# A change to a kernel

A Trainium2 kernel in raw Bass. Each change is traced through the code before it is run; then its result is given, and at the end why.

## The inputs

From the reference program:

~~~python
D_MODEL = 2048
BATCH = 1
SEQ = 256
DEPTH = 1
HEAD_DIM = 128
A_HEADS = 12
DILATED_PATTERNS = ((128, 1), (512, 4), (2048, 16))
B_HEADS = 8
M_HEADS = 4
M_HEAD_DIM = 256
MEM_LEN = 256
A_WIDTH = A_HEADS * HEAD_DIM
B_WIDTH = B_HEADS * HEAD_DIM
M_WIDTH = M_HEADS * M_HEAD_DIM
N_BRANCH = 3
BLK = 128
REL_BUCKETS = 32
REL_MAX_DIST = 2048
EPS = 1e-6
IN_WIDTHS = (A_WIDTH, A_WIDTH, A_WIDTH, A_WIDTH,
             B_WIDTH, B_WIDTH, B_WIDTH, B_WIDTH, B_HEADS,
             M_WIDTH, M_WIDTH, N_BRANCH * D_MODEL)
IN_COLS = 4 * A_WIDTH + 4 * B_WIDTH + B_HEADS + 2 * M_WIDTH + N_BRANCH * D_MODEL
kernel_name = "hybrid_gated_dilated_fox_memory_block"
_drawn_inputs = setup_inputs
def setup_inputs(seed: int = 0) -> dict:
    key = jax.random.key(seed)
    ks = jax.random.split(key, 20)
    f32 = jnp.float32
    def gain(k, shape):
        return 1.0 + 0.02 * jax.random.normal(k, shape, f32)
    return {
        "x": jax.random.normal(ks[0], (BATCH, SEQ, D_MODEL), f32),
        "mem": jax.random.normal(ks[1], (BATCH, MEM_LEN, D_MODEL), f32),
        "norm_g": gain(ks[2], (DEPTH, D_MODEL)),
        "mem_norm_g": gain(ks[3], (DEPTH, D_MODEL)),
        "w_in": jax.random.normal(ks[4], (DEPTH, D_MODEL, IN_COLS), f32) * D_MODEL ** -0.5,
        "b_forget": jnp.linspace(2.0, 6.0, B_HEADS, dtype=f32)[None]
                    + 0.1 * jax.random.normal(ks[5], (DEPTH, B_HEADS), f32),
        "b_gate": 0.02 * jax.random.normal(ks[6], (DEPTH, N_BRANCH, D_MODEL), f32),
        "rel_bias": 0.1 * jax.random.normal(ks[7], (REL_BUCKETS, A_HEADS), f32),
        "q_norm_a": gain(ks[8], (DEPTH, HEAD_DIM)),
        "k_norm_a": gain(ks[9], (DEPTH, HEAD_DIM)),
        "q_norm_b": gain(ks[10], (DEPTH, HEAD_DIM)),
        "k_norm_b": gain(ks[11], (DEPTH, HEAD_DIM)),
        "q_norm_m": gain(ks[12], (DEPTH, M_HEAD_DIM)),
        "k_norm_m": gain(ks[13], (DEPTH, M_HEAD_DIM)),
        "w_mem_kv": jax.random.normal(ks[14], (DEPTH, D_MODEL, 2 * M_WIDTH), f32) * D_MODEL ** -0.5,
        "w_proj_a": jax.random.normal(ks[15], (DEPTH, A_WIDTH, D_MODEL), f32) * A_WIDTH ** -0.5,
        "w_proj_b": jax.random.normal(ks[16], (DEPTH, B_WIDTH, D_MODEL), f32) * B_WIDTH ** -0.5,
        "w_proj_m": jax.random.normal(ks[17], (DEPTH, M_WIDTH, D_MODEL), f32) * M_WIDTH ** -0.5,
        "w_out": jax.random.normal(ks[18], (DEPTH, D_MODEL, D_MODEL), f32) * D_MODEL ** -0.5,
    }
def setup_inputs(seed=0):
    import zlib
    import numpy as np
    out = dict(_drawn_inputs(seed))
    spreads = {}
    factors = {'norm_g': 8.0,
     'mem_norm_g': 8.0,
     'b_gate': 8.0,
     'rel_bias': 8.0,
     'q_norm_a': 8.0,
     'k_norm_a': 8.0,
     'q_norm_b': 8.0,
     'k_norm_b': 8.0,
     'q_norm_m': 8.0,
     'k_norm_m': 8.0}
    for name, (base, spread) in spreads.items():
        noise = np.random.default_rng([zlib.crc32(name.encode()), seed]).standard_normal(out[name].shape)
        drawn = base * np.exp(spread * noise) if base else spread * noise
        out[name] = __import__('jax').numpy.asarray(drawn.astype(out[name].dtype))
    for name, factor in factors.items():
        out[name] = (out[name] * factor).astype(out[name].dtype)
    return out
~~~

## The kernel

This version passes the check below. Parts that the changes do not touch are left out, as marked.

~~~python
import math
import numpy as np
import concourse.bass as bass
from concourse import mybir
from concourse.alu_op_type import AluOpType as ALU
F32 = mybir.dt.float32
F32R = mybir.dt.float32r
ACT = mybir.ActivationFunctionType
AX = mybir.AxisListType
P = 128
D = 2048
S = 256
TT = S // P
KT = D // P
CW = 512
A_HEADS, B_HEADS, M_HEADS, HD, MD = 12, 8, 4, 128, 256
# ... lines 17 to 23 left out
LK = 4
X_COLS = (0, 256, 512, 1024, 1536, 2048)
U_X = (None, None, 1, 3, 5)
U_SUMX = ((4, 0, 1024), (6, 1024, 512), (7, 1536, 512)), ((3, 0, 1024), (5, 1024, 512), (7, 1536, 512))
UK = 2
RING = 4
CU = KT // UK
BODY_U = 4 * CU
PROJ_K = (MW // P, AW // P, BW // P)
MERGE_U = 3 * CU + sum(PROJ_K) // UK
M_GROUPS = MW // CW
A_GROUPS = AW // CW
B_GROUPS = BW // CW
AB_GROUPS = A_GROUPS + B_GROUPS
GROUPS = M_GROUPS + AB_GROUPS
# ... lines 39 to 51 stand in the diff
U_TURN = (15, 23)
U_SCALE = 22
U_BIAS = 28
# ... lines 55 to 57 left out
U_PROBT = 9
U_PCOPY = 14
# ... lines 60 to 71 left out
def fixed(n, value):
    return isinstance(n, int) and n == value
def hybrid_block(nc, x, mem, norm_g, mem_norm_g, w_in, b_forget, b_gate, rel_bias,
# ... lines 75 to 78 left out
    hT = [sb("hT_hi", [P, KT, S], F32R), sb("hT_lo", [P, KT, S], F32R)]
    mT = [sb("mT_hi", [P, KT, S], F32R), sb("mT_lo", [P, KT, S], F32R)]
    ozT = [sb("ozT_hi", [P, sum(PROJ_K), S], F32R), sb("ozT_lo", [P, sum(PROJ_K), S], F32R)]
    raw = sb("w_raw", [P, RING, LK, CW])
    whi = sb("w_hi", [P, RING, UK, CW], F32R)
    wlo = sb("w_lo", [P, RING, UK, CW], F32R)
    group = sb("group", [P, 8 * 1024])
    def part(at, n):
        return group[:, at:at + n]
# ... lines 88 to 92 left out
    probs = part(5120, 4 * SEG).rearrange("p (h c) -> p h c", h=4)
    probs_m = part(5120, 1024).rearrange("p (h t c) -> p h t c", h=2, t=TT)
    bias = part(5120 + 4 * SEG, 4 * SEG).rearrange("p (h c) -> p h c", h=4)
    squares32 = part(5120 + 4 * SEG, 1024)
# ... lines 97 to 109 stand in the diff
    res = [r.rearrange("p (t c) -> p t c", t=TT) for r in res]
    cst = sb("cst", [P, P + S + S])
    ident = cst[:, 0:P]
    tri = cst[:, P:P + S]
    causal = cst[:, P + S:P + 2 * S]
    oh = sb("oh", [33, SEG])
    rel = sb("rel", [33, A_HEADS])
    dvec = oh[0:A_HEADS, :]
    gains = sb("gains", [P, 8])
# ... lines 119 to 127 stand in the diff
    half = sb("half", [P, 8])
    gx = sb("gx", [P, KT])
    gm = sb("gm", [P, KT])
# ... lines 131 to 133 left out
    rsx = sb("rsx", [P, 4])
# ... lines 135 to 144 left out
    crow_dram = nc.dram_tensor("forget_sums", (B_HEADS, S), F32, kind="Internal").ap()
    bias_dram = nc.dram_tensor("bias_tiles", (AB_GROUPS, P, 4, SEG), F32, kind="Internal").ap()
    turn_dram = [nc.dram_tensor(f"turned_{n}", (P, 4, 256), F32, kind="Internal").ap() for n in ("q", "k", "oz")]
    prob_dram = {k: nc.dram_tensor("turned_probs_" + k, (P, 4, n * 32), F32, kind="Internal").ap()
                 for k, n in prob_blocks.items()}
# ... lines 150 to 159 stand in the diff
    hi_done, lo_done, unit_used = sem("hi_done"), sem("lo_done"), sem("unit_used")
# ... lines 161 to 167 stand in the diff
    m_turned, m_out, m_in = sem("m_turned"), sem("m_out"), sem("m_in")
    squares, sums, means, roots = sem("squares"), sem("sums"), sem("means"), sem("roots")
    turned, turn_out = sem("turned"), sem("turn_out")
    prob_turned, prob_out, prob_in = sem("prob_turned"), sem("prob_out"), sem("prob_in")
    qT_in, kT_in, q_scaled = sem("qT_in"), sem("kT_in"), sem("q_scaled")
    z_tanh, gains_set = sem("z_tanh"), sem("gains_set")
    bias_in, bias_out, forget_out = sem("bias_in"), sem("bias_out"), sem("forget_out")
    gb_in, gate_tanh = sem("gb_in"), sem("gate_tanh")
# ... lines 176 to 184 stand in the diff
    x_c = x.rearrange("b (t p) d -> (b p) t d", p=P)
    w_in_v = w_in.rearrange("l (k p) n -> (l p) k n", p=P)
# ... lines 187 to 191 left out
    def body_chunks(kind, b):
        if kind == "m":
            return [(w_in_v[:, :, M0:], b * CW), (w_kv_v, b * CW), (w_kv_v[:, :, MW:], b * CW),
                    (w_in_v[:, :, M0 + MW:], b * CW)]
# ... lines 196 to 214 stand in the diff
                    for k in range(0, tiles, LK):
                        slot = i % RING
                        if i >= RING:
# ... lines 218 to 237 stand in the diff
                        if before is None and i == 4:
                            mem_half(1)
                            sp.dma_start(cst[:, P:], consts[:, P:]).then_inc(cst_in, 16)
                        if beside is not None:
                            beside(i)
                        i += 1
            def spread(dram, tile, signal):
                for i in range(4):
                    rows = slice(32 * i, 32 * i + 32)
                    sp.dma_start(dram[:, i].rearrange("(j p) n -> p j n", j=4),
                                 tile[rows].rearrange("p (j n) -> p j n", j=4)).then_inc(signal, 16)
            def gather(tile, dram, signal):
                sp.dma_start(tile, dram.rearrange("p i n -> p (i n)")).then_inc(signal, 16)
            def turn_write(norm, w):
                sp.wait_ge(turned, norm + 1)
# ... lines 253 to 261 left out
            def prob_turn(kind, a, i):
                if i == L_PROBT:
                    sp.wait_ge(prob_turned, a + 1)
                    spread(prob_dram[kind], prob_squares[kind], prob_out)
                if i == L_PROBT + 1:
                    sp.wait_ge(prob_out, 64 * a + 64)
                    gather(prob_squares[kind], prob_dram[kind], prob_in)
# ... lines 269 to 306 left out
            def merge(n, first, u0, before):
                c = (n - first) * CW
                views = [(w_in_v[:, :, G0 + i * D:], KT) for i in (2, 0, 1)]
# ... lines 310 to 315 stand in the diff
                loads([(w[:, :, first * CW:], c, tiles) for w, tiles in views], u0, before, beside)
            m0 = GROUPS * BODY_U
            merge(0, 0, m0, 2 * CU)
            with sp.Fori(1, NCH) as n:
# ... lines 320 to 322 left out
        def _(pool):
            pool.memset(half[:], -0.5).then_inc(pre["half"], 1)
            pool.wait_ge(pre["half"], 1)
            pool.memset(rel[32:33, :], 1.0).then_inc(pre["rel"], 1)
            pool.wait_ge(pre["rel"], 1)
            pool.wait_ge(pre["meanx"], 1)
            pool.tensor_tensor(rsx[:, 0:2], msx[:, 0:2], half[:, 0:2], ALU.pow).then_inc(pre["rootx"], 1)
            for i in range(2 * M_GROUPS):
                pool.wait_ge(means, i + 1)
                pool.tensor_tensor(rs[:, 0:4], ms[:, 0:4], half[:, 0:4], ALU.pow).then_inc(roots, 1)
                if i == 0:
                    pool.wait_ge(pre["meanm"], 1)
                    pool.wait_ge(pre["rootx"], 1)
                    pool.tensor_tensor(rsx[:, 2:4], msx[:, 2:4], half[:, 0:2], ALU.pow).then_inc(pre["rootm"], 1)
            with pool.Fori(2 * M_GROUPS, 2 * GROUPS) as i:
                pool.wait_ge(means, i + 1)
                pool.tensor_tensor(rs[:], ms[:], half[:], ALU.pow).then_inc(roots, 1)
        @block.scalar
        def _(act):
# ... lines 342 to 349 stand in the diff
                    act.wait_ge(unit_used, u0 + s - RING + 1)
                elif not fixed(u0, 0):
# ... lines 352 to 359 stand in the diff
                for i, (g, w) in enumerate(((q_norm_a, 1), (k_norm_a, 1), (q_norm_b, 1), (k_norm_b, 1),
                                            (q_norm_m, 2), (k_norm_m, 2))):
                    col = i if w == 1 else 4 + 2 * (i - 4)
                    act.dma_start(gains[:, col:col + w], g.rearrange("l (h p) -> p (l h)", p=P))\
                       .then_inc(small_in, 16)
            act.dma_start(rel[0:32, :], rel_bias).then_inc(small_in, 16)
            act.dma_start(oh[:], onehot).then_inc(small_in, 16)
            act.dma_start(bf[:], b_forget.to_broadcast([P, B_HEADS])).then_inc(small_in, 16)
            def tokens_hi(j):
                act.wait_ge(pre["gx"], 1)
# ... lines 370 to 377 stand in the diff
                act.dma_start(bias_dram[g, :, :, d0:d0 + n].rearrange("p h c -> h p c"), src).then_inc(bias_out, 16)
            def beside_first(s):
                for i, (u, c0, n) in enumerate(U_SUMX[0]):
                    if s == u:
# ... lines 382 to 389 stand in the diff
                if s == 1:
                    with nc.allow_non_contiguous_dma(reason="eight columns, once"):
                        act.dma_start(wf[:], w_in_v[:, :, F0:F0 + B_HEADS]).then_inc(wf_in, 16)
                for r in range(2):
                    for j in range(4):
                        if s == 8 + 3 * r + j // 2:
                            act.wait_ge(pre["mTp"], 4 * r + j + 1)
                            for i in range(2):
                                k = 8 * r + 2 * j + i
                                o = act.activation(mT[0][:, k], side[j][:, i * S:(i + 1) * S], ACT.Copy,
                                                   scale=gm[:, k:k + 1])
                            o.then_inc(pre["mT_hi"], 1)
                if s == 9:
                    act.wait_ge(wf_in, 16)
                    act.activation(wf_hi, wf[:], ACT.Copy).then_inc(pre["wf_hi"], 1)
                if s == 17:
                    act.wait_ge(pre["vneg"], 1)
# ... lines 407 to 422 left out
                if s in U_CROW:
                    i = U_CROW.index(s)
                    act.wait_ge(*((turn_out, 64 * 2) if i else (pre["crow_out"], 16)))
                    rows = crow_dram[4 * i:4 * i + 4].rearrange("(o h) c -> o h c", o=1)
# ... lines 427 to 450 left out
            def scale_q(kind, g):
# ... lines 452 to 460 left out
                if kind == "m":
                    for i in range(2):
                        o = act.activation(blocks[:, i::2], landed[:, i::2], ACT.Copy,
                                           scale=gq[:, AB_GROUPS + i:AB_GROUPS + i + 1])
# ... lines 465 to 486 left out
            def split_oz(k0, a, t):
                act.wait_ge(oz_in, 16 * a + 16)
                act.wait_ge(pre["fb"], 1)
                dst = ozT[0][:, bass.ds(k0, 4), t * P:(t + 1) * P].rearrange("p b (i s) -> p b i s", i=4)
                act.activation(dst, oz_landed[:, t], ACT.Copy).then_inc(oz_hi, 1)
            def attention(kind, a, k0, s):
                if s in U_PROBS:
                    exps(kind, a, U_PROBS.index(s))
                if s in U_SPLIT:
                    split_oz(k0, a, U_SPLIT.index(s))
            def body(kind, g, b, lc, attn):
                u0 = g * BODY_U
# ... lines 499 to 539 left out
            def merged_split(n, t):
                act.wait_ge(m_in, 16 * n + 16)
                act.wait_ge(unit_used, M_GROUPS * BODY_U)
                dst = mT[0][:, bass.ds(4 * n, 4), t * P:(t + 1) * P].rearrange("p b (i s) -> p b i s", i=4)
# ... lines 544 to 579 left out
            u0 = m0 + NCH * MERGE_U
            act.wait_ge(chunk_taken, 2 * (4 * GROUPS + 6 * NCH - 1))
            for n in range(NCH):
                act.dma_start(res[n], x_c[:, :, n * CW:(n + 1) * CW]).then_inc(res_in, 16)
            for s in range(NCH * CU):
# ... lines 585 to 587 left out
                if s >= CU and s % CU == 5:
                    n = s // CU - 1
                    act.wait_ge(chunk_taken, 2 * (4 * GROUPS + 6 * NCH + n + 1))
                    act.dma_start(out_v[:, :, n * CW:(n + 1) * CW], res[n]).then_inc(out_sem, 16)
            for t in range(TT):
                act.wait_ge(chunk_taken, 2 * (4 * GROUPS + 6 * NCH + NCH - 1) + t + 1)
                act.dma_start(out_v[:, t, (NCH - 1) * CW:], res[NCH - 1][:, t]).then_inc(out_sem, 16)
            act.wait_ge(out_sem, 16 * (NCH + 1))
# ... lines 596 to 601 stand in the diff
            def chain(name, n, ins):
                ins.then_inc(pre[name], 1)
                dve.wait_ge(pre[name], n)
            def token_squares(i, c0, n):
                dve.wait_ge(pre["xT"], (c0 + n) // 256)
                xr = x_sb[:, 1, c0:c0 + n]
                dve.tensor_tensor_reduce(out=xr, in0=xr, in1=xr, scale=1.0, scalar=0.0, op0=ALU.mult,
# ... lines 609 to 618 stand in the diff
                heads, dim = (4, HD) if kind == "ab" else (2, MD)
                dve.wait_ge(squares, 2 * norm + 2)
# ... lines 621 to 625 left out
            def normalise(kind, norm, w, t):
# ... lines 627 to 632 left out
                dve.scalar_tensor_tensor(qn[:, t].rearrange("p (h d) -> p h d", d=dim),
                                         acc[w][t][:].rearrange("p (h d) -> p h d", d=dim), rsx[:, x:x + 1], r,
                                         ALU.mult, ALU.mult).then_inc(chunk_taken, 1)
# ... lines 636 to 651 left out
            def logits(kind, a, step):
                dve.wait_ge(scores_done, 2 * a + step + 1)
# ... lines 654 to 658 left out
                dve.wait_ge(pv_done, 2 * a)
                dve.wait_ge(oz_out, 64 * a)
                dve.memset(spare[:, step:step + 1], 0.0)
                for h in (2 * step, 2 * step + 1):
                    for i, c0, n in ((2 * h, 0, 2 * P), (2 * h + 1, 2 * P, P)):
                        o = dve.tensor_tensor_reduce(out=probs[:, h, c0:c0 + n], in0=side[h][:, c0:c0 + n],
                                                     in1=bias[:, h, c0:c0 + n], scale=1.0, scalar=3e38,
                                                     op0=ALU.add, op1=ALU.min, accum_out=rmin[:, i:i + 1])
                o.then_inc(logits_done, 1)
            def turn_probs(kind, a):
# ... lines 669 to 674 stand in the diff
                dve.wait_ge(prob_in, 16 * a + 16)
# ... lines 676 to 689 stand in the diff
                dve.reciprocal(inv[:, 0:n], den[:, 0:n]).then_inc(inv_done, 1)
                dve.wait_ge(inv_done, a + 1)
# ... lines 692 to 695 left out
            def gate_output(kind, a, step):
                dve.wait_ge(pv_done, 2 * a + step + 1)
                dve.wait_ge(rden_done, a + 1)
                dve.wait_ge(chunk_taken, 8 * a + 8)
                for j in range(2):
                    for t in range(TT):
                        if kind == "m":
                            if j:
                                continue
                            i, c0, n, ps = 2 * step + t, step * MD, MD, side[step][:, t * MD:(t + 1) * MD]
                        else:
                            h = 2 * step + j
                            i, c0, n = 2 * h + 1 - t, h * HD, HD
# ... lines 709 to 717 left out
                              silz.rearrange("p t (b j s) -> p (t b) j s", b=4, j=4)).then_inc(oz_turned, 1)
            def split_oz(k0, a, t):
# ... lines 720 to 735 stand in the diff
                if s == U_OZT:
                    turn_oz(a)
                if s in U_SPLIT:
                    split_oz(k0, a, U_SPLIT.index(s))
            def forget_bias(i):
# ... lines 741 to 745 left out
                o.then_inc(pre["fbias"], 1)
                dve.wait_ge(pre["fbias"], 2 * i + 1)
# ... lines 748 to 751 left out
                o.then_inc(pre["fbias"], 1)
            def beside_first(s):
# ... lines 754 to 756 left out
                if s == 8:
                    dve.wait_ge(pre["sumx0"], 3)
                    dve.wait_ge(pre["sumx1"], 3)
                    dve.reduce_sum(ssx[:, 0:2], sqx[:], AX.X).then_inc(pre["sumx"], 1)
                    dve.wait_ge(pre["sumx"], 1)
                    dve.tensor_scalar(msx[:, 0:2], ssx[:, 0:2], 1.0 / D, EPS, ALU.mult, ALU.add)\
                       .then_inc(pre["meanx"], 1)
                    dve.wait_ge(small_in, 16 * 9)
                    for i in range(AB_GROUPS):
                        c = 0 if i < A_GROUPS else 2
                        dve.scalar_tensor_tensor(gq[:, i:i + 1], gains[:, c:c + 1], -HD ** -0.5,
# ... lines 768 to 774 stand in the diff
                if s == 13:
                    dve.wait_ge(pre["rootx"], 1)
                    dve.tensor_scalar(hrx[:], rsx[:, 0:2], 0.5, None, ALU.mult).then_inc(pre["halfx"], 1)
                if s == 9:
                    dve.wait_ge(pre["wf_hi"], 1)
                    dve.tensor_tensor(wf_lo, wf[:], wf_hi.bitcast(F32), ALU.subtract).then_inc(pre["wf_lo"], 1)
                for r in range(2):
                    for j in range(4):
                        if s == 8 + 3 * r + j // 2:
                            dve.wait_ge(pre["mT_hi"], 4 * r + j + 1)
                            for i in range(2):
                                k = 8 * r + 2 * j + i
                                o = dve.scalar_tensor_tensor(mT[1][:, k], side[j][:, i * S:(i + 1) * S],
                                                             gm[:, k:k + 1], mT[0][:, k].bitcast(F32),
                                                             ALU.mult, ALU.subtract)
# ... lines 790 to 801 stand in the diff
                if s == 18:
                    dve.wait_ge(pre["e"], 1)
                    dve.tensor_scalar(ls[4][:], ls[3][:], 1.0, None, ALU.add).then_inc(pre["u"], 1)
                if s == 20:
                    dve.wait_ge(pre["ln"], 1)
                    chain("log1p", 1, dve.tensor_scalar(ls[1][:], ls[4][:], -1.0, None, ALU.add))
                    chain("log1p", 2, dve.tensor_tensor(ls[2][:], ls[3][:], ls[1][:], ALU.subtract))
                    chain("log1p", 3, dve.reciprocal(ls[6][:], ls[4][:]))
                    chain("log1p", 4, dve.tensor_tensor(ls[1][:], ls[2][:], ls[6][:], ALU.mult))
                    chain("log1p", 5, dve.tensor_tensor(ls[2][:], ls[1][:], ls[5][:], ALU.add))
                    chain("log1p", 6, dve.tensor_scalar(ls[6][:], ls[0][:], 0.0, None, ALU.min))
                    chain("log1p", 7, dve.tensor_tensor(ls[7][:], ls[6][:], ls[2][:], ALU.subtract))
                    dve.tensor_copy(ls[3][:], ls[7][:]).then_inc(pre["lf"], 1)
                if s == 23:
                    dve.wait_ge(pre["ccol"], 1)
                    dve.tensor_copy(ccol[:].rearrange("p t h -> p (t h)"), side[0][:, 0:TT * B_HEADS])\
                       .then_inc(pre["ccol_sb"], 1)
                    dve.tensor_copy(cT, side[1][0:B_HEADS, 0:S]).then_inc(pre["crow_sb"], 1)
# ... lines 820 to 825 left out
            def body(kind, g, attn, b=None):
                u0 = g * BODY_U
# ... lines 828 to 862 left out
            dve.tensor_copy(gm[:], acc[0][1][:, KT:2 * KT]).then_inc(pre["gx"], 1)
# ... lines 864 to 869 left out
            c0 = 4 * GROUPS
# ... lines 871 to 883 left out
            def merged_split(n, t):
                dve.wait_ge(m_hi, 2 * n + t + 1)
                hi, lo = (o[:, bass.ds(4 * n, 4), t * P:(t + 1) * P].rearrange("p b (i s) -> p b i s", i=4) for o in mT)
                dve.tensor_tensor(lo, oz_landed[:, t], hi.bitcast(F32), ALU.subtract).then_inc(m_lo, 1)
            def last_split(n, bank):
                dve.wait_ge(m_hi, 2 * n + bank + 1)
                tiles = slice(4 * n + 2 * bank, 4 * n + 2 * bank + 2)
                dve.tensor_tensor(mT[1][:, tiles], side[bank][:].rearrange("p (k s) -> p k s", k=2),
                                  mT[0][:, tiles].bitcast(F32), ALU.subtract).then_inc(m_lo, 1)
            def merge(n, attn):
                u0, c = m0 + n * MERGE_U, c0 + 6 * n
                for s in range(MERGE_U):
                    lo(u0, s)
                    if attn:
# ... lines 898 to 904 stand in the diff
                        if s == U_MERGEDT:
                            turn_merged(n - 1)
                        if s in U_MERGED_SPLIT:
                            merged_split(n - 1, U_MERGED_SPLIT.index(s))
                    for i in range(3):
                        for t in range(TT):
                            if s == 8 * i + 10 + t:
                                dve.wait_ge(unit_used, u0 + (i + 1) * CU)
                                dve.wait_ge(gb_in, 48 * n + 48)
                                if attn:
                                    dve.wait_ge(scores_done if i < 2 else pv_done, 2 * GROUPS)
# ... lines 916 to 939 left out
            u0 = m0 + NCH * MERGE_U
# ... lines 941 to 960 left out
        def _(pe):
            def passes(s, x_pair, k, j, t, banks, first, last):
                tok = slice(t * P, (t + 1) * P)
                hi, lo = x_pair[0][:, k + j, tok], x_pair[1][:, k + j, tok]
                pe.matmul(banks[t][:], hi, whi[:, s % RING, j], start=first and j == 0, stop=False)
# ... lines 966 to 973 stand in the diff
                        o = passes(s, x_pair, k, j, t, banks, first, last)
                o.then_inc(unit_used, 1)
            def chunk_free(c):
                pe.wait_ge(chunk_taken, 2 * c - 2)
            def transposes(banks, src, done):
                for blk in range(4):
                    for t in range(TT):
                        c0 = (blk % 2) * S + t * P
# ... lines 982 to 984 left out
            def scores(kind, a, step):
                pe.wait_ge(q_scaled, a + 1)
                pe.wait_ge(kT_in, 16 * a + 16)
                if fixed(a, 0):
                    pe.wait_ge(pre["crow_sb"], 1)
                else:
                    pe.wait_ge(oz_done, 2 * a)
                if kind == "m":
                    for t in range(TT):
                        for i in range(2):
                            o = pe.matmul(side[step][:, t * S:(t + 1) * S], qT[:, t, 2 * step + i],
                                          kT[:, :, 2 * step + i], start=i == 0, stop=i == 1)
                else:
                    for h in (2 * step, 2 * step + 1):
# ... lines 999 to 1016 stand in the diff
                bank = side[step]
                if kind == "m":
# ... lines 1019 to 1022 left out
                else:
                    for j in range(2):
                        h = 2 * step + j
                        cols = slice(h * HD, (h + 1) * HD)
                        pe.matmul(bank[:, j * S + P:(j + 1) * S], probs[:, h, 0:P], v_sb[:, 0, cols],
                                  start=True, stop=False)
                        pe.matmul(bank[:, j * S + P:(j + 1) * S], probs[:, h, P:2 * P], v_sb[:, 1, cols],
                                  start=False, stop=True)
# ... lines 1031 to 1042 stand in the diff
            def tokens_T(b):
                pe.wait_ge(x_in[b], 16)
                for j in range(X_COLS[b] // 256, X_COLS[b + 1] // 256):
                    if j >= 6:
                        pe.wait_ge(pre["x_lo"], 2 * (j - 5))
# ... lines 1048 to 1055 stand in the diff
                    pe.transpose(acc[0][0][:, 0:P], ident, ident)
            pe.wait_ge(ident_in, 16)
            keep_clock(4)
# ... lines 1059 to 1068 stand in the diff
                if s in (7, 10):
                    r = (7, 10).index(s)
                    pe.wait_ge(mem_in[r], 16)
                    pe.wait_ge(*((pre["mT_lo"], 4) if r else (pre["x_lo"], KT)))
                    for k in range(8 * r, 8 * r + 8):
                        bank = side[(k % 8) // 2]
                        for t in range(TT):
                            c0 = (k % 2) * S + t * P
                            o = pe.transpose(bank[:, c0:c0 + P], mem_sb[:, t, k * P:(k + 1) * P], ident)
                        if k % 2:
                            o.then_inc(pre["mTp"], 1)
                if s == 12:
# ... lines 1081 to 1090 stand in the diff
                    pe.wait_ge(pre["rel"], 1)
                    pe.matmul(side[2][0:A_HEADS, 0:SEG], rel[:], oh[:], start=True, stop=True)\
                      .then_inc(pre["dvec"], 1)
# ... lines 1094 to 1101 stand in the diff
                    pe.wait_ge(cst_in, 16)
                    pe.wait_ge(pre["lf"], 1)
                    pe.matmul(side[0][:, 0:B_HEADS], tri[:, 0:P], ls[7][:, 0], start=True, stop=True)
# ... lines 1105 to 1107 left out
                    pe.matmul(side[1][0:B_HEADS, P:S], ls[7][:, 1], tri[:, 0:P], start=False, stop=True)\
                      .then_inc(pre["ccol"], 1)
            def body(kind, g, attn):
                u0 = g * BODY_U
# ... lines 1112 to 1131 left out
            c0 = 4 * GROUPS
            def merge(n, attn):
                u0, c = m0 + n * MERGE_U, c0 + 6 * n
                s = 0
                chunks = [(hT, 0, KT)] * 3 + [(ozT, OZ_M, PROJ_K[0]), (ozT, OZ_A, PROJ_K[1]), (ozT, OZ_B, PROJ_K[2])]
                for w, (pair, k0, tiles) in enumerate(chunks):
# ... lines 1138 to 1144 stand in the diff
                        s += 1
            merge(0, ("ab", GROUPS - 1, OZ_A + 4 * (AB_GROUPS - 1)))
            with pe.Fori(1, NCH) as n:
                merge(n, None)
            u0, c = m0 + NCH * MERGE_U, c0 + 6 * NCH
# ... lines 1150 to 1201 left out
~~~

## The check

Each version is built for the chip and then run in the instruction-level simulator with its race detector on. The run must end, and the outputs must be finite and agree with the reference within bounds. A version can fail by a data race, a semaphore race, a deadlock, NaN or inf, wrong values, a read of memory that it has not written, or a refusal by the build. The simulator fills memory that was never written with NaN and refuses most reads of bytes that still belong to an earlier tile.

## Change 1, to the kernel above

~~~diff
--- before.py
+++ after.py
@@ -39,13 +39,11 @@
 NCH = D // CW
 OZ_M, OZ_A, OZ_B = 0, PROJ_K[0], PROJ_K[0] + PROJ_K[1]
 SEG = 3 * P
-S_SCORES = (0, 1)
-S_PROBT = (9, 10)
+S_SCORES = 1
 S_PV = 14
 U_Z = (2, 3)
 U_LOGITS = (3, 5)
 U_PROBS = (4, 6)
-U_COPY = (12, 13)
 U_OZ = (17, 18)
 U_SQ = (10, 18)
 U_NORM = (13, 21)
@@ -97,13 +95,16 @@
     prob_blocks = {"m": 4 * TT, "ab": 4 * 3}
     prob_flat = {k: part(5120, n * P) for k, n in prob_blocks.items()}
     prob_squares = {k: part(5120 + 4 * SEG, n * P) for k, n in prob_blocks.items()}
+    prob_blocks["last"], prob_flat["last"], prob_squares["last"] = 4 * 3, prob_flat["ab"], part(0, 4 * SEG)
     oz_squares = part(5120, 1024)
     oz_landed = part(3 * 1024, 1024).rearrange("p (i t b s) -> p t b i s", i=4, t=TT, b=4)
+    gx_rows, gm_rows = part(0, P)[0:KT], part(P, P)[0:KT]
+    x_sb = part(2 * D, 2 * D).rearrange("p (t d) -> p t d", t=TT)
     mem_sb = part(0, 2 * D).rearrange("p (t c) -> p t c", t=TT)
     waste = part(3 * D, D)
-    fbT = part(5120, S)[0:B_HEADS]
+    fbT = part(5120, S)[0:2 * B_HEADS]
     cT = part(5120, S)[0:B_HEADS]
-    gates = [part(1024 * i, 1024).rearrange("p (t c) -> p t c", t=TT) for i in range(3)]
+    gates = [part(at, 1024).rearrange("p (t c) -> p t c", t=TT) for at in (4096, 1024, 2048)]
     merged, product = silz, qn
     gate_b = part(5120 + 4 * SEG, 3 * CW).rearrange("p (i c) -> p i c", i=3)
     res = [part(0, 1024), part(1024, 1024), part(5120, 1024), part(5120 + 4 * SEG, 1024)]
@@ -119,9 +120,8 @@
     gq = sb("gq", [P, AB_GROUPS + 2])
     gcur = sb("gcur", [P, 1])
     wf = sb("wf", [P, KT, B_HEADS])
-    gx_rows, gm_rows = part(0, P)[0:KT], part(P, P)[0:KT]
-    x_sb = part(2 * D, 2 * D).rearrange("p (t d) -> p t d", t=TT)
-    wf_hi, wf_lo = (o[:, 0, 0:KT * B_HEADS].rearrange("p (k h) -> p k h", k=KT) for o in ozT)
+    wf_both = ozT[0][:, 0, 0:KT * 2 * B_HEADS].rearrange("p (k h) -> p k h", k=KT)
+    wf_hi, wf_lo = wf_both[:, :, 0:B_HEADS], wf_both[:, :, B_HEADS:]
     bf = sb("bf", [P, B_HEADS])
     ls = [sb(f"ls{i}", [P, TT, B_HEADS]) for i in range(8)]
     ccol = sb("ccol", [P, TT, B_HEADS])
@@ -150,10 +150,12 @@
     acc = [[nc.alloc_psum_tensor(f"acc{c}{t}", [P, CW], F32) for t in range(TT)] for c in range(2)]
     side = [nc.alloc_psum_tensor(f"side{i}", [P, CW], F32) for i in range(4)]
     x_banks = side + acc[1] + side[0:2]
+    def x_bank(k):
+        return (acc[1][0] if k == 1 else x_banks[k // 2])[:, k % 2 * S:k % 2 * S + S]
     sem = nc.alloc_semaphore
     load_in = [sem(f"load_in{i}") for i in range(RING)]
     x_in = [sem(f"x_in{i}") for i in range(len(U_X))]
-    first_half_in = [sem(f"first_half_in{i}") for i in range(2)]
+    first_tile_in, first_half_in = [sem(f"first_tile_in{i}") for i in range(UK)], sem("first_half_in")
     g_in, mem_in = sem("g_in"), [sem(f"mem_in{i}") for i in range(2)]
     ident_in, cst_in = sem("ident_in"), sem("cst_in")
     small_in, wf_in = sem("small_in"), sem("wf_in")
@@ -161,7 +163,7 @@
     tail_done = sem("tail_done")
     chunk_taken = sem("chunk_taken")
     scores_done, logits_done, probs_done = sem("scores_done"), sem("logits_done"), sem("probs_done")
-    probT_done, probT_copied, pv_done = sem("probT_done"), sem("probT_copied"), sem("pv_done")
+    probT_copied, pv_done = sem("probT_copied"), sem("pv_done")
     inv_done, rden_done, oz_done = sem("inv_done"), sem("rden_done"), sem("oz_done")
     oz_turned, oz_out, oz_in = sem("oz_turned"), sem("oz_out"), sem("oz_in")
     oz_hi, oz_lo = sem("oz_hi"), sem("oz_lo")
@@ -176,9 +178,9 @@
     mixed, mergedT_done, m_hi, m_lo = sem("mixed"), sem("mergedT_done"), sem("m_hi"), sem("m_lo")
     res_in, out_sem = sem("res_in"), sem("out_sem")
     pre = {n: sem("pre_" + n) for n in (
-        "half rel gains gxT gx sumx0 sumx1 sumx meanx rootx halfx xT x_hi x_lo wf_hi wf_lo dvec dvec_sb dvec_out "
+        "half rel gains gxT gx sumx0 sumx1 sumx meanx rootx halfx xT x_hi x_lo wf_hi wf_lo dvec dvec_sb dvec_out w_hi w_lo "
         "summ meanm rootm mTp mT_hi mT_lo "
-        "fbT fbT_sb fb v0 v1 vneg e u ln log1p lf ccol ccol_sb crow_sb crow_out crow_in0 crow_in1 fbias").split()}
+        "fbT fbT_sb fb vb v0 v1 vneg e u ln log1p lf ccol ccol_sb crow_sb crow_out crow_in0 crow_in1 fbias").split()}
     x_v = x.rearrange("b (t p) d -> (b p) t d", p=P)
     mem_v = mem.rearrange("b (t p) d -> (b p) t d", p=P)
     out_v = out.rearrange("b (t p) d -> (b p) t d", p=P)
@@ -196,19 +198,21 @@
         if kind == "a":
             return [(w_in_v[:, :, i * AW:], b * CW) for i in range(4)]
         return [(w_in_v[:, :, B0 + i * BW - A_GROUPS * CW:], b * CW) for i in range(4)]
+    def x_cols(b):
+        return slice(X_COLS[b], X_COLS[b + 1])
     block = nc.Block()
     with block as block:
         @block.sync
         def _(sp):
             sp.dma_start(ident, consts[:, 0:P]).then_inc(ident_in, 16)
+            sp.dma_start(gx_rows, norm_g.rearrange("l (k p) -> (l k) p", p=P)).then_inc(g_in, 16)
             def load(view, col, k, slot):
                 sp.dma_start(raw[:, slot], view[:, k:k + LK, bass.ds(col, CW)]).then_inc(load_in[slot], 16)
             def mem_half(i):
                 cols = slice(i * D // 2, (i + 1) * D // 2)
                 sp.dma_start(mem_sb[:, :, cols], mem_v[:, :, cols]).then_inc(mem_in[i], 16)
-            def x_block(b):
-                cols = slice(X_COLS[b], X_COLS[b + 1])
-                sp.dma_start(x_sb[:, :, cols], x_v[:, :, cols]).then_inc(x_in[b], 16)
+            def sp_x(b):
+                sp.dma_start(x_sb[:, :, x_cols(b)], x_v[:, :, x_cols(b)]).then_inc(x_in[b], 16)
             def loads(chunks, u0, before, beside=None):
                 i = 0
                 for view, col, tiles in chunks:
@@ -218,20 +222,22 @@
                             sp.wait_ge(lo_done, u0 + 2 * (i - RING) + 2)
                         elif before is not None:
                             sp.wait_ge(lo_done, u0 + 2 * (last_use(slot, before) - before) + 2)
-                        if before is None and i < 2:
-                            for b in range(2):
-                                tiles_b = slice(UK * b, UK * b + UK)
-                                sp.dma_start(raw[:, slot, tiles_b], view[:, k:k + LK][:, tiles_b, bass.ds(col, CW)])\
-                                  .then_inc((first_half_in[i], load_in[slot])[b], 16)
-                                if i == 0 and b == 0:
-                                    x_block(0)
-                                    x_block(1)
-                                elif b:
-                                    x_block(i + 2)
+                        if before is None and i == 0:
+                            for j in range(UK):
+                                sp.dma_start(raw[:, 0, j], view[:, j, bass.ds(col, CW)]).then_inc(first_tile_in[j], 16)
+                            sp_x(1)
+                            sp.dma_start(raw[:, 0, UK:], view[:, UK:LK, bass.ds(col, CW)]).then_inc(load_in[0], 16)
+                            sp_x(2)
+                        elif before is None and i == 1:
+                            sp.dma_start(raw[:, 1, 0:UK], view[:, k:k + UK, bass.ds(col, CW)])\
+                              .then_inc(first_half_in, 16)
+                            sp.dma_start(raw[:, 1, UK:], view[:, k + UK:k + LK, bass.ds(col, CW)])\
+                              .then_inc(load_in[1], 16)
+                            sp_x(3)
                         else:
                             load(view, col, k, slot)
                         if before is None and i == 2:
-                            x_block(4)
+                            sp_x(4)
                         if before is None and i == 3:
                             sp.wait_ge(pre["gx"], 1)
                             mem_half(0)
@@ -310,6 +316,7 @@
                 views += [(w_pm, PROJ_K[0]), (w_pa, PROJ_K[1]), (w_pb, PROJ_K[2])]
                 def beside(i):
                     if fixed(n, 0):
+                        prob_turn("last", GROUPS - 1, i)
                         oz_turn(GROUPS - 1, i)
                     else:
                         merged_turn(n - 1, i)
@@ -342,8 +349,14 @@
             def hi(u0, s, lc, before=BODY_U):
                 ld = s // 2
                 slot = ld % RING
-                if fixed(u0, 0) and s in (0, 2):
-                    act.wait_ge(first_half_in[s // 2], 16)
+                if fixed(u0, 0) and s == 0:
+                    for j in range(UK):
+                        act.wait_ge(first_tile_in[j], 16)
+                        act.activation(whi[:, 0, j], raw[:, 0, j], ACT.Copy)\
+                           .then_inc(hi_done if j else pre["w_hi"], 1)
+                    return
+                if fixed(u0, 0) and s == 2:
+                    act.wait_ge(first_half_in, 16)
                 else:
                     act.wait_ge(load_in[slot], 16 * lc[slot] + 16 * (ld // RING + 1))
                 if s >= RING:
@@ -352,8 +365,8 @@
                     act.wait_ge(unit_used, u0 + last_use(s, before) - before + 1)
                 act.activation(whi[:, s % RING], raw[:, slot, UK * (s % 2):UK * (s % 2) + UK], ACT.Copy)\
                    .then_inc(hi_done, 1)
-            for rows, g in ((gx_rows, norm_g), (gm_rows, mem_norm_g)):
-                act.dma_start(rows, g.rearrange("l (k p) -> (l k) p", p=P)).then_inc(g_in, 16)
+            act.dma_start(x_sb[:, :, x_cols(0)], x_v[:, :, x_cols(0)]).then_inc(x_in[0], 16)
+            act.dma_start(gm_rows, mem_norm_g.rearrange("l (k p) -> (l k) p", p=P)).then_inc(g_in, 16)
             act.wait_ge(pre["half"], 1)
             act.activation(spare[:, 0:1], half[:, 0:1], ACT.Tanh)
             with nc.allow_non_contiguous_dma(reason="vectors of a few hundred words, once"):
@@ -370,8 +383,8 @@
                 act.wait_ge(pre["xT"], j + 1)
                 for i in range(2):
                     k = 2 * j + i
-                    o = act.activation(hT[0][:, k], x_banks[j][:, i * S:(i + 1) * S], ACT.Copy, scale=gx[:, k:k + 1])
-                o.then_inc(pre["x_hi"], 1)
+                    act.activation(hT[0][:, k], x_bank(k), ACT.Copy, scale=gx[:, k:k + 1])\
+                       .then_inc(pre["x_hi"], 1)
             def gather_bias(g, piece):
                 c0, n, d0 = ((0, 2 * P, 0), (P, P, 2 * P))[piece]
                 src = bass.AP(rel_dram.tensor, g * 4 * SEG + P - 1 + c0, [[SEG, 4], [-1, P], [1, n]])
@@ -382,8 +395,8 @@
                         act.wait_ge(pre["xT"], (c0 + n) // 256)
                         xr = x_sb[:, 0, c0:c0 + n]
                         act.activation(xr, xr, ACT.Square, accum_out=sqx[:, 0, i:i + 1]).then_inc(pre["sumx0"], 1)
-                if s in (12, 13):
-                    t = s - 12
+                if s in (13, 14):
+                    t = s - 13
                     act.wait_ge(*(pre["summ"], t) if t else (pre["sumx1"], 3))
                     act.activation(waste, mem_sb[:, t], ACT.Square, accum_out=ssx[:, 2 + t:3 + t])\
                        .then_inc(pre["summ"], 1)
@@ -596,6 +609,12 @@
         @block.vector
         def _(dve):
             def lo(u0, s):
+                if fixed(u0, 0) and s == 0:
+                    for j in range(UK):
+                        dve.wait_ge(*((hi_done, 1) if j else (pre["w_hi"], 1)))
+                        dve.tensor_tensor(wlo[:, 0, j], raw[:, 0, j], whi[:, 0, j].bitcast(F32), ALU.subtract)\
+                           .then_inc(lo_done if j else pre["w_lo"], 1)
+                    return
                 dve.wait_ge(hi_done, u0 + s + 1)
                 dve.tensor_tensor(wlo[:, s % RING], raw[:, (s // 2) % RING, UK * (s % 2):UK * (s % 2) + UK],
                                   whi[:, s % RING].bitcast(F32), ALU.subtract).then_inc(lo_done, 1)
@@ -609,10 +628,10 @@
                                          op1=ALU.add, accum_out=sqx[:, 1, i:i + 1]).then_inc(pre["sumx1"], 1)
             def tokens_lo(j):
                 dve.wait_ge(pre["gx"], 1)
-                dve.wait_ge(pre["x_hi"], j + 1)
                 for i in range(2):
                     k = 2 * j + i
-                    dve.scalar_tensor_tensor(hT[1][:, k], x_banks[j][:, i * S:(i + 1) * S], gx[:, k:k + 1],
+                    dve.wait_ge(pre["x_hi"], 2 * j + 2 if j else i + 1)
+                    dve.scalar_tensor_tensor(hT[1][:, k], x_bank(k), gx[:, k:k + 1],
                                              hT[0][:, k].bitcast(F32), ALU.mult, ALU.subtract)\
                        .then_inc(pre["x_lo"], 1)
             def norm_sums(g, norm, kind):
@@ -669,6 +688,8 @@
                 dve.wait_ge(probs_done, 2 * a + 2)
                 if fixed(a, 0):
                     dve.wait_ge(forget_out, 16 * B_GROUPS)
+                elif fixed(a, GROUPS - 1):
+                    dve.wait_ge(scores_done, 2 * GROUPS)
                 dve.transpose(prob_squares[kind].rearrange("p (j n s) -> p n j s", j=4, s=32),
                               prob_flat[kind].rearrange("p (n j s) -> p n j s", j=4, s=32)).then_inc(prob_turned, 1)
             def order_probs(kind, a):
@@ -676,14 +697,6 @@
                 dve.tensor_copy(prob_flat[kind].rearrange("p (n i s) -> p n i s", i=4, s=32),
                                 prob_squares[kind].rearrange("p (i n s) -> p n i s", i=4, s=32))\
                    .then_inc(probT_copied, 2)
-            def copy_probT(kind, a, step):
-                dve.wait_ge(probT_done, step + 1)
-                if kind == "m":
-                    o = dve.tensor_copy(probs_m[:, step].rearrange("p t c -> p (t c)"), side[step][:])
-                else:
-                    for h in (2 * step, 2 * step + 1):
-                        o = dve.tensor_copy(probs[:, h], side[h][:, 0:SEG])
-                o.then_inc(probT_copied, 1)
             def half_inverse(kind, a):
                 n = 8 if kind == "ab" else 4
                 dve.wait_ge(probs_done, 2 * a + 2)
@@ -720,16 +733,13 @@
                 dve.wait_ge(oz_hi, 2 * a + t + 1)
                 hi, lo = (o[:, bass.ds(k0, 4), t * P:(t + 1) * P].rearrange("p b (i s) -> p b i s", i=4) for o in ozT)
                 dve.tensor_tensor(lo, oz_landed[:, t], hi.bitcast(F32), ALU.subtract).then_inc(oz_lo, 1)
-            def attention(kind, a, k0, s, last=False):
+            def attention(kind, a, k0, s):
                 if s in U_LOGITS:
                     logits(kind, a, U_LOGITS.index(s))
-                if s == U_PROBT and not last:
-                    turn_probs(kind, a)
-                if s == U_PCOPY and not last:
-                    order_probs(kind, a)
-                if s in U_COPY and last:
-                    copy_probT(kind, a, U_COPY.index(s))
-                if s == U_COPY[1] + 1:
+                if s == U_PROBT:
+                    turn_probs("last" if fixed(a, GROUPS - 1) else kind, a)
+                if s == U_PCOPY:
+                    order_probs("last" if fixed(a, GROUPS - 1) else kind, a)
                     half_inverse(kind, a)
                 if s in U_OZ:
                     gate_output(kind, a, U_OZ.index(s))
@@ -768,7 +778,7 @@
                                                  gains[:, c + 1:c + 2], ALU.mult, ALU.mult)
                     dve.scalar_tensor_tensor(gq[:, AB_GROUPS:], gains[:, 4:6], -MD ** -0.5, gains[:, 6:8],
                                              ALU.mult, ALU.mult).then_inc(pre["gains"], 1)
-                if s == 14:
+                if s == 15:
                     dve.wait_ge(pre["summ"], TT)
                     dve.tensor_scalar(msx[:, 2:4], ssx[:, 2:4], 1.0 / D, EPS, ALU.mult, ALU.add)\
                        .then_inc(pre["meanm"], 1)
@@ -790,12 +800,17 @@
                             o.then_inc(pre["mT_lo"], 1)
                 if s == 14:
                     dve.wait_ge(pre["fbT"], 1)
-                    dve.tensor_copy(fbT, side[0][0:B_HEADS, 0:S]).then_inc(pre["fbT_sb"], 1)
+                    dve.tensor_copy(fbT, side[0][0:2 * B_HEADS, 0:S]).then_inc(pre["fbT_sb"], 1)
                 if s == 16:
                     dve.wait_ge(pre["fb"], 1)
+                    both = side[1][:, 0:TT * 2 * B_HEADS].rearrange("p (t w h) -> p t w h", t=TT, w=2)
                     for t in range(TT):
-                        o = dve.scalar_tensor_tensor(ls[0][:, t], side[1][:, t * B_HEADS:(t + 1) * B_HEADS],
-                                                     rsx[:, t:t + 1], bf[:], ALU.mult, ALU.add)
+                        o = dve.scalar_tensor_tensor(ls[1][:, t], both[:, t, 1], rsx[:, t:t + 1], bf[:],
+                                                     ALU.mult, ALU.add)
+                    chain("vb", 1, o)
+                    for t in range(TT):
+                        o = dve.scalar_tensor_tensor(ls[0][:, t], both[:, t, 0], rsx[:, t:t + 1], ls[1][:, t],
+                                                     ALU.mult, ALU.add)
                     chain("v0", 1, o)
                     chain("v1", 1, dve.tensor_scalar(ls[1][:], ls[0][:], -1.0, None, ALU.mult))
                     dve.tensor_tensor(ls[2][:], ls[0][:], ls[1][:], ALU.min).then_inc(pre["vneg"], 1)
@@ -898,7 +913,7 @@
                         for t in range(TT):
                             if s == U_Z[t] + 1:
                                 silu(attn[1], t)
-                        attention(*attn, s, last=True)
+                        attention(*attn, s)
                     else:
                         if s in (2, 3):
                             mix_last(n - 1, s - 2, c - 1)
@@ -966,8 +981,13 @@
                 pe.matmul(banks[t][:], hi, wlo[:, s % RING, j], start=False, stop=False)
                 return pe.matmul(banks[t][:], lo, whi[:, s % RING, j], start=False, stop=last and j == UK - 1)
             def unit(u0, s, x_pair, k, banks, first, last):
-                pe.wait_ge(lo_done, u0 + s + 1)
+                if not fixed(u0 + s if isinstance(u0, int) else u0, 0):
+                    pe.wait_ge(lo_done, u0 + s + 1)
                 for j in range(UK):
+                    if isinstance(u0, int) and u0 + s == 0:
+                        if j:
+                            tokens_T(1)
+                        pe.wait_ge(*((lo_done, 1) if j else (pre["w_lo"], 1)))
                     if isinstance(u0, int) and u0 + s < CU:
                         pe.wait_ge(pre["x_lo"], k + j + 1)
                     for t in range(TT):
@@ -999,18 +1019,6 @@
                         pe.matmul(side[h][:, 0:S], qT[:, 1, h], kT[:, :, h], start=True, stop=True)
                         o = pe.matmul(side[h][:, S:SEG], qT[:, 0, h], kT[:, 0, h], start=True, stop=True)
                 o.then_inc(scores_done, 1)
-            def probT(kind, a, step):
-                pe.wait_ge(probs_done, 2 * a + step + 1)
-                if kind == "m":
-                    for t in range(TT):
-                        for k in range(TT):
-                            c0 = (2 * t + k) * P
-                            o = pe.transpose(side[step][:, c0:c0 + P], probs_m[:, step, t, k * P:(k + 1) * P], ident)
-                else:
-                    for h in (2 * step, 2 * step + 1):
-                        for c0 in range(0, SEG, P):
-                            o = pe.transpose(side[h][:, c0:c0 + P], probs[:, h, c0:c0 + P], ident)
-                o.then_inc(probT_done, 1)
             def pv(kind, a, step):
                 pe.wait_ge(probT_copied, 2 * a + step + 1)
                 pe.wait_ge(chunk_taken, 8 * a + 6)
@@ -1031,12 +1039,10 @@
                         o = pe.matmul(bank[:, j * S:j * S + P], probs[:, h, 2 * P:], v_sb[:, 0, cols],
                                       start=True, stop=True)
                 o.then_inc(pv_done, 1)
-            def attention(kind, a, k0, s, last=False):
-                for step in range(2):
-                    if s == S_SCORES[step]:
-                        scores(kind, a, step)
-                    if s == S_PROBT[step] and last:
-                        probT(kind, a, step)
+            def attention(kind, a, k0, s):
+                if s == S_SCORES:
+                    scores(kind, a, 0)
+                    scores(kind, a, 1)
                 if s == S_PV:
                     pv(kind, a, 0)
                     pv(kind, a, 1)
@@ -1048,8 +1054,7 @@
                     for i in range(2):
                         for t in range(TT):
                             k = 2 * j + i
-                            c0 = i * S + t * P
-                            o = pe.transpose(x_banks[j][:, c0:c0 + P], x_sb[:, t, k * P:(k + 1) * P], ident)
+                            o = pe.transpose(x_bank(k)[:, t * P:t * P + P], x_sb[:, t, k * P:(k + 1) * P], ident)
                     o.then_inc(pre["xT"], 1)
             def keep_clock(n):
                 for _ in range(n):
@@ -1059,10 +1064,9 @@
             pe.wait_ge(g_in, 32)
             pe.transpose(acc[0][1][:, 0:KT], gx_rows, ident[0:KT, 0:KT])
             pe.transpose(acc[0][1][:, KT:2 * KT], gm_rows, ident[0:KT, 0:KT]).then_inc(pre["gxT"], 1)
-            for b in range(2):
-                keep_clock((8, 4)[b])
-                tokens_T(b)
-            keep_clock(8)
+            keep_clock(4)
+            tokens_T(0)
+            keep_clock(10)
             def beside_first(s):
                 if s in U_X:
                     tokens_T(U_X.index(s))
@@ -1081,10 +1085,10 @@
                     pe.wait_ge(pre["mT_lo"], 8)
                     pe.wait_ge(pre["wf_lo"], 1)
                     for k in range(KT):
-                        dst = side[0][0:B_HEADS, 0:S]
-                        pe.matmul(dst, wf_hi[:, k], hT[0][:, k], start=k == 0, stop=False)
-                        pe.matmul(dst, wf_hi[:, k], hT[1][:, k], start=False, stop=False)
-                        o = pe.matmul(dst, wf_lo[:, k], hT[0][:, k], start=False, stop=k == KT - 1)
+                        pe.matmul(side[0][0:2 * B_HEADS, 0:S], wf_both[:, k], hT[0][:, k], start=k == 0, stop=False,
+                                  skip_group_check=True)
+                        o = pe.matmul(side[0][0:B_HEADS, 0:S], wf_hi[:, k], hT[1][:, k], start=False,
+                                      stop=k == KT - 1, skip_group_check=True)
                     o.then_inc(pre["fbT"], 1)
                 if s == 13:
                     pe.wait_ge(small_in, 16 * 9)
@@ -1094,8 +1098,8 @@
                 if s == 15:
                     pe.wait_ge(pre["fbT_sb"], 1)
                     for t in range(TT):
-                        o = pe.transpose(side[1][:, t * B_HEADS:(t + 1) * B_HEADS], fbT[:, t * P:(t + 1) * P],
-                                         ident[0:B_HEADS, 0:B_HEADS])
+                        o = pe.transpose(side[1][:, 2 * t * B_HEADS:2 * (t + 1) * B_HEADS],
+                                         fbT[:, t * P:(t + 1) * P], ident[0:2 * B_HEADS, 0:2 * B_HEADS])
                     o.then_inc(pre["fb"], 1)
                     pe.wait_ge(pre["dvec_sb"], 1)
                 if s == 22:
@@ -1138,7 +1142,7 @@
                     chunk_free(c + w)
                     for k in range(0, tiles, UK):
                         if attn:
-                            attention(*attn, s, last=True)
+                            attention(*attn, s)
                             if w >= 3 and k == 0:
                                 pe.wait_ge(oz_lo, 2 * (M_GROUPS, M_GROUPS + A_GROUPS, GROUPS)[w - 3])
                         unit(u0, s, pair, k0 + k, acc[w % 2], k == 0, k == tiles - UK)
~~~

### Trace

1. The diff in order.
- Constants: `S_SCORES` becomes 1; `S_PROBT` and `U_COPY` go.
- Buffers: a "last" entry for probabilities, with squares at group words 0..1535; `fbT` grows to 16 partitions; `gates[0]` moves from 0 to 4096.
- `wf_both` packs the forget weights' hi and lo into `ozT[0]`.
- `x_bank(k)` sends k=1 to `acc[1][0]`.
- Semaphores: `first_tile_in`, a single `first_half_in`, and `w_hi`, `w_lo`, `vb`; `probT_done` goes.
- SP and ACT: the first loads are split per tile, x block 0 and `gm_rows` move to ACT, `gx_rows` moves to SP, and merge 0 gains `prob_turn("last", ...)`.
- ACT and DVE: unit 0 splits per tile, `x_hi` counts per k, and the memory squares move to s=13,14 with their mean at s=15.
- DVE and PE: the last group takes the DRAM turn, both score steps run at s=1, the forget matmul is 16 rows wide, and `tokens_T(1)` moves into unit 0.

2. First weight unit. SP loads `raw[:, 0, 0]` and `raw[:, 0, 1]`, each on its own `first_tile_in[j]`. ACT waits 16 on each and raises `w_hi` to 1, then `hi_done` to 1. DVE's j=0 waits `w_hi` 1 and raises `w_lo`; j=1 waits `hi_done` 1 and raises `lo_done` to 1. PE waits `w_lo` 1 for j=0 and `lo_done` 1 for j=1. Unit 1 still reads `raw[:, 0, 2:4]` after `load_in[0]` 16; unit 2 waits `first_half_in` 16 and unit 3 `load_in[1]` 16. Counts agree.

3. Does moving `tokens_T(1)` create a cycle? PE does j=0 after `w_lo` 1 and `x_lo` 1, then transposes k=2,3 and raises `xT` to 2. A cycle needs ACT or DVE to handle token pair 1 before weight unit 0. Unit 0 itself needs only `x_lo` 2, which is pair 0. The ACT and DVE body loops that order these calls are left out; printed lines show no cycle.

4. Bank of k=1. Pair 0 uses `side[0]` columns 0..255 and `acc[1][0]` columns 256..511, so DVE may read k=0 while ACT reads k=1: different banks. Pair 4 holds k=8,9 in `acc[1][0]`, so k=9 reuses the bytes of k=1, while the token wait printed starts at `j >= 6`. Is pair 4 ordered? It belongs to block 3, called at s=3. PE has by then passed `pe.wait_ge(pre["x_lo"], k + j + 1)` with value 2 in unit 0, and DVE posts that after reading k=1, itself after ACT's `x_hi` 2. That line closes it. For j=4 DVE waits `x_hi` 10, after both ACT reads, so that bank is not shared in time. Pair 6 waits `x_lo` 2, pair 7 `x_lo` 4. Chunk 1 writes `acc[1]` only after units have waited up to `x_lo` 16.

5. Early DMAs. `g_in` takes 16 from SP and 16 from ACT; the only printed wait is 32, the full total. `x_in[0]` has one DMA. Rows for gains lie at 0..255, and SP waits `pre["gx"]` before `mem_half(0)` overwrites them.

6. Forget gate. `wf_both` is 16*16=256 words, exactly one S row of `ozT[0]`. ACT writes columns 0..7 after `wf_in`; DVE writes 8..15 and PE waits `wf_lo` 1. The k=0 matmul starts 16 rows by 256 columns of `side[0]`; the next one adds hi-weight times lo-token into rows 0..7. By the Trainium skill's PSUM page the bits are per quadrant and column; they are set for those columns, and nothing else opens a group there, so both row sets accumulate. Rows 8..15 hold lo times hi, the old third product. The final `stop` covers eight rows, but `skip_group_check=True` is given on both, and the skill gives `last_mm` no effect on data.

7. Each transpose makes 16 columns, 32 in all; the view `(t w h)` takes w=1 with the bias into `ls[1]`, `chain("vb", 1, o)` waits, then w=0 adds `ls[1]`. Each DVE instruction has one PSUM tensor. `ls[1]` is overwritten only after the `v0` chain. Later `split_oz` waits `pre["fb"]` before writing `ozT[0]`, which protects `wf_both`.

8. Memory squares. ACT writes `waste` (6144..8191) at s=13,14 from `mem_sb`; the DVE wait on `summ` 2 moves to s=15. `U_TURN` is also 15, and the turn probably uses `squares32` at 6656..7679, inside `waste`. If the turn ran ahead of `beside_first(15)` with no wait of its own on `summ`, a write pair would be unordered. The order within that step and the turn's own waits are left out, so this stays a residual risk. Pool computes the first `roots` before waiting on `meanm`, so the later mean does not block the s=13 norm.

9. Last group's turn. DVE at s=9 writes words 0..1535. Who reads there? The old gate code used `scores_done` for `gates[0:2]` at 0..2047, which suggests qT and kT; the added `dve.wait_ge(scores_done, 2 * GROUPS)` covers those. SP waits `prob_turned` 7, spreads to its own DRAM tensor, waits `prob_out` 64*6+64=448, gathers, and DVE waits `prob_in` 112 before `order_probs`. `probT_copied` rises by 2 to 14; `pv` waits 13 and 14. Step indices match the body's, so a loop wait in merge 0 has the same shape.

10. Gates. `gates[0]` at 4096 is written at s=10,11 after `scores_done`; `gates[1]` at s=18 is after `order_probs` at 14, since DVE has by then waited `pv_done` in `gate_output`, and `pv` waits for `probT_copied`, which `order_probs` raises. What lives at 4096 is left out. `oz_landed` at 3072 would fit `silz`, leaving `qn`, which is also `product`, at 4096. `qn` is finished for the last group by the time its scores are done. In the mixing, `product` would be needed only from the second branch if the first writes `merged` directly; those lines are left out, so this stays an inference.

11. Scores at s=1. Both steps keep `q_scaled`, `kT_in` and `oz_done`; the logits start at s=3, so nothing waits for scores at s=0. Removing `probT` removes its `probs_done` wait, yet `pv` follows `probT_copied`, which follows `probs_done` 2a+2. `half_inverse` stays at s=14 with its own wait.

12. No printed line gives a failure. The riskiest new access is k=9 landing on the bytes of k=1, closed by PE's wait on `x_lo` 2 in unit 0. What remains is hidden order: steps 3, 8 and 10. The forecast is that the version passes.

Verdict before the run: it passes the check (chance of passing: 73 in 100).

### Result

The version passed the check. It also gave the right result on a Trainium2 chip.

## Why change 1 passed

A near version failed with a data race:

~~~text
PsumBankConflict: PSUM bank conflict (core 0): DVE READ(side1) and the earlier Activation READ(side1) both use PSUM bank 5, partitions 0-31, and nothing orders them: the earlier instruction is Activation instruction #18 and engine DVE is only synchronized with Activation instructions through #17.
Prior Instruction I-909 : ACT Activation out=[dt.float32r@hT_hi_set+768:[[4096, 128], [1, 256]]] in=[dt.float32@side1_set+256:[[512, 128], [1, 256]], 0, dt.float32@gx_set+3:[[16, 128], [1, 1]], 0] func=ActivationFunctionType.Copy  update:S[pre_x_hi]++1
[cut]
~~~

From that version to this one:

~~~diff
--- before.py
+++ after.py
@@ -631,5 +631,5 @@
                 for i in range(2):
                     k = 2 * j + i
-                    dve.wait_ge(pre["x_hi"], k + 1)
+                    dve.wait_ge(pre["x_hi"], 2 * j + 2 if j else i + 1)
                     dve.scalar_tensor_tensor(hT[1][:, k], x_bank(k), gx[:, k:k + 1],
                                              hT[0][:, k].bitcast(F32), ALU.mult, ALU.subtract)\
~~~

The place most easily broken is `tokens_lo`. ACT now raises `x_hi` once per k, while k=2j and k=2j+1 share a bank for every j except 0. The Trainium skill's PSUM page decides it: ScalarE and VectorE may not touch one bank and quadrant at once, reads against reads and disjoint columns included.

The line that holds is `dve.wait_ge(pre["x_hi"], 2 * j + 2 if j else i + 1)`. For j=1 both DVE reads of `side1` wait for 4, so ACT has read k=2 and k=3. Only j=0 takes `i + 1`, and there `x_bank` puts k=0 in `side[0]` and k=1 in `acc[1][0]`.

The near version waited `k + 1`. For k=2 that is 3, met while ACT still reads k=3. The message's ACT instruction is that read: `hT_hi_set+768` is 3*256, with `gx_set+3` and `side1_set+256`, updating `pre_x_hi`. It says DVE is synchronized only through #17 while this read is #18. The DVE instruction is cut from the message; it is likely k=2.

Before the change, one increment after both ACT reads and a wait of `j + 1` protected each bank. The bytes k=9 reuses from k=1 are kept by PE's wait on `x_lo` 2 in unit 0.

The trace in hindsight. The forecast was right. Step 4 decided it: for j=4 the wait is 10, after both ACT reads, and pair 0 sits in two banks. The same expression gives 4 at j=1, the pair where the near version failed; the trace did not run that trip. Step 12 ranked k=9 over k=1 as riskiest, a different access in the same step. On recounting, step 1 has one false item: `gm_rows` does not move to ACT, since ACT already loaded both gain rows before the change; only `gx_rows` and x block 0 change queue. The count in step 5 is unaffected. Steps 3, 8 and 10 rested on left-out lines, with guesses about `squares32`, `silz` and `qn`; the pass and the right chip result show no failure from those three doubts, though not the hidden order itself.

To carry over. When a completion count is made finer, from one per bank to one per half bank, check that each wait on the other engine still covers every read of that bank, and relax it only where the halves lie in different banks or different quadrants.
